# A change to a kernel

A Trainium2 kernel in raw Bass. Each change is traced through the code before it is run; then its result is given, and at the end why.

## The inputs

From the reference program:

~~~python
D_MODEL = 1024
BATCH = 1
SEQ = 512
DEPTH = 2
N_MIXERS = 2
ROPE_THETA = 10000.0
EPS = 1e-6
Q_BLOCK = 128
NEG_INF = -1e30
MAX_POS_OFFSET = 1024
DA_HEAD_DIM = 64
DA_HEADS = D_MODEL // (2 * DA_HEAD_DIM)
MLA_HEADS = 16
MLA_NOPE = 64
MLA_ROPE = 32
MLA_V = 64
MLA_Q_RANK = 384
MLA_KV_RANK = 256
N_GROUPS = 4
EXPERTS_PER_GROUP = 8
TOP_K = 2
EXPERT_FF = 256
kernel_name = "hybrid_diffattn_mla_hmoe_adaln"
~~~

The reference program's inputs, by name, type and shape:

~~~text
x: float32 [1, 512, 1024]
c: float32 [1, 1024]
positions: int32 [1, 512]
ada_w: float32 [2, 1024, 6144]
ada_b: float32 [2, 6144]
norm_mix: float32 [2, 1024]
norm_ffn: float32 [2, 1024]
da_w_qkv: float32 [1, 1024, 3072]
da_q_norm: float32 [1, 64]
da_k_norm: float32 [1, 64]
da_lambda_q1: float32 [1, 64]
da_lambda_k1: float32 [1, 64]
da_lambda_q2: float32 [1, 64]
da_lambda_k2: float32 [1, 64]
da_subln: float32 [1, 128]
da_w_o: float32 [1, 1024, 1024]
mla_w_in: float32 [1, 1024, 672]
mla_q_a_norm: float32 [1, 384]
mla_kv_a_norm: float32 [1, 256]
mla_w_uq: float32 [1, 384, 1536]
mla_w_ukv: float32 [1, 256, 2048]
mla_q_nope_norm: float32 [1, 64]
mla_q_pe_norm: float32 [1, 32]
mla_k_nope_norm: float32 [1, 64]
mla_k_pe_norm: float32 [1, 32]
mla_w_o: float32 [1, 1024, 1024]
moe_w_group: float32 [2, 1024, 4]
moe_b_group: float32 [2, 4]
moe_w_router: float32 [2, 1024, 32]
moe_b_router: float32 [2, 4, 8]
moe_w1: float32 [2, 4, 8, 1024, 256]
moe_w3: float32 [2, 4, 8, 1024, 256]
moe_w2: float32 [2, 4, 8, 256, 1024]
~~~

## The kernel

This version passes the check below. Parts that the changes do not touch are left out, as marked.

~~~python
import math
from contextlib import ExitStack
import concourse.bass as bass
from concourse import mybir
F32 = mybir.dt.float32
I32 = mybir.dt.int32
ALU = mybir.AluOpType
ACT = mybir.ActivationFunctionType
AX = mybir.AxisListType
P = 128
D = 1024
S = 512
T = S // P
C = D // P
# ... lines 15 to 19 left out
NOPE, ROPE, VD = 64, 32, 64
QK = NOPE + ROPE
MLA_H = 16
QR, KVR = 384, 256
QRC, KVC = QR // P, KVR // P
# ... lines 25 to 32 stand in the diff
NR = G + E
UNIT = 2048
# ... lines 35 to 40 stand in the diff
PI_B = 0.0019350051879882812
PI_C = TWO_PI - PI_A - PI_B
class Chain:
    def __init__(self, eng, sem):
        self.eng, self.sem, self.n = eng, sem, 0
    def link(self, instruction):
        self.n += 1
        instruction.then_inc(self.sem, 1)
        self.eng.wait_ge(self.sem, self.n)
def wait(eng, sem, value):
    if isinstance(value, int) and value <= 0:
        return
    eng.wait_ge(sem, value)
def ada_after(n):
    before = AHEAD + sum(2 if m % 3 < 2 else 1 for m in range(n))
# ... lines 56 to 82 left out
def build(nc, A, inv_da, inv_mla, out):
    stack = ExitStack()
    with stack:
        enter = stack.enter_context
        def sb(name, shape, dt=F32):
            return enter(nc.sbuf_tensor(name, shape, dt))
        sems = {}
        def sem(name):
            if name not in sems:
                sems[name] = enter(nc.semaphore("s_" + name))
            return sems[name]
        mod_d = nc.dram_tensor("mod_d", [2, 6 * D], F32)
        xn_d = [nc.dram_tensor(f"xn_d{l}", [S, D], F32) for l in range(2)]
        y_d = [nc.dram_tensor(f"y_d{l}", [2 * S, D], F32) for l in range(2)]
        tab_d = [nc.dram_tensor(f"tab_d{l}", [NSLOT, 1], I32) for l in range(2)]
        ring = sb("ring", [P, RING, UNIT])
        X = sb("X", [P, T, D])
        RA = sb("RA", [P, 4096])
        RH = sb("RH", [P, 4096])
        RV = sb("RV", [P, 4096])
        RQK = sb("RQK", [P, RING * UNIT])
        SCR = sb("SCR", [P, 4096])
        PS = sb("PS", [P, 3072])
        GM = sb("GM", [P, D])
        GF = sb("GF", [P, D])
        MR = sb("MR", [P, NH])
        ident = sb("ident", [P, P])
# ... lines 110 to 112 left out
        WGR = sb("WGR", [P, C, NR])
        RT = sb("RT", [P, T, 4, ROPE])
        small = sb("small", [P, 1088])
        idx = sb("idx", [P, 2, NPAIR], I32)
# ... lines 117 to 123 stand in the diff
            n = math.prod(shape)
            v = small[:, bump[0]:bump[0] + n]
            bump[0] += n
            assert bump[0] <= 1088
            if len(shape) == 2:
                return v.rearrange("p (a b) -> p a b", a=shape[0])
            if len(shape) == 3:
                return v.rearrange("p (a b c) -> p a b c", a=shape[0], b=shape[1])
            return v
        MODC = sm(2, 4, C)
        NRM = sm(2, 2, C)
        GC = sm(4, C)
        cc = sm(C)
# ... lines 137 to 146 left out
        lam = sm(4)
        subc = sm(1)
        qnc, knc = sm(1), sm(1)
        qan, kvan = sm(QRC), sm(KVC)
# ... lines 151 to 160 stand in the diff
            v = region[:, at:at + math.prod(shape)]
            if len(shape) == 2:
                return v.rearrange("p (a b) -> p a b", a=shape[0])
            if len(shape) == 3:
                return v.rearrange("p (a b c) -> p a b c", a=shape[0], b=shape[1])
            if len(shape) == 4:
                return v.rearrange("p (a b c d) -> p a b c d", a=shape[0], b=shape[1], c=shape[2])
            return v
# ... lines 169 to 171 left out
        OT = view(RA, 0, C, S)
# ... lines 173 to 186 left out
        xgT = [view(RV, 2048 + 1024 * b, C, P) for b in range(2)]
        ysb = [view(PS, 1024 * b, D) for b in range(2)]
        sil = view(PS, 2048, FF)
        hid = view(PS, 2048 + FF, 2, P)
        hidT = view(PS, 2048 + 2 * FF, 2, P)
        YP = [view(RH, 0, 2, D), view(RH, 2048, 2, D), view(RA, 0, 2, D), view(RA, 2048, 2, D)]
        bank = [ring, RQK[:, :].rearrange("p (s n) -> p s n", s=RING)]
        PB = [enter(nc.psum_tensor(f"PB{n}", [P, NH], F32)) for n in range(8)]
# ... lines 195 to 212 left out
        w1 = [A["moe_w1"][l].rearrange("g e (p c) f -> (g e) p (c f)", c=C) for l in range(2)]
        w3 = [A["moe_w3"][l].rearrange("g e (p c) f -> (g e) p (c f)", c=C) for l in range(2)]
        w2 = [A["moe_w2"][l].rearrange("g e (p c) d -> (g e) p (c d)", c=FF // P) for l in range(2)]
        def slots(l):
            return [(first_slot[l] + k) % RING for k in range(6)]
        block = enter(nc.Block())
        @block.sync
        def _(sp):
            def stream(l):
                for src, k, slot, held in plan[l]:
                    if held:
                        sp.wait_ge(sem(held[0]), held[1])
                    cols = src.shape[-1]
                    dst = ring[:, slot, 0:k * cols].rearrange("p (k n) -> p k n", k=k)
                    sp.dma_start(dst, src).then_inc(s_w[slot], 16)
            def experts(l, b, free, e0, e1, arrive):
                for k, (w, e) in enumerate(((w1, e0), (w1, e1), (w3, e0), (w3, e1), (w2, e0), (w2, e1))):
                    free(k)
                    src = w[l][bass.ds(e, 1)].rearrange("a p n -> p (a n)")
                    sp.dma_start(bank[b][:, slots(l)[k], :], src).then_inc(arrive(k), 16)
            def main(l, i, b):
                def free(k):
                    if isinstance(i, int) and i == 0:
                        if b == 0:
                            name, value = moe_holder[l][slots(l)[k]]
                            sp.wait_ge(sem(name), value)
                        if b == 1:
                            sp.wait_ge(sem("sc"), 32 * (l + 1))
                    else:
                        sp.wait_ge(sem(f"{'aby'[k // 2]}{l}"), 2 * i + b - 1)
                experts(l, b, free, 4 * i + 2 * b, 4 * i + 2 * b + 1,
                        lambda k: s_w[RING * b + slots(l)[k]])
            for l in range(2):
# ... lines 246 to 248 left out
                with sp.Fori(1, PAIRS // 2) as i:
                    for b in range(2):
# ... lines 251 to 262 stand in the diff
            sp.wait_ge(sem("out"), 16 * T)
        @block.tensor
        def _(pe):
            mm = nc.tensor.matmul
# ... lines 267 to 269 left out
                return ring[:, slot, :]
            def ada(u):
# ... lines 272 to 282 stand in the diff
                for t in range(T):
                    pe.wait_ge(sem("xn"), 4 * k + t + 1)
                    for c in range(C):
                        last = nc.tensor.transpose(PB[c][:, t * P:(t + 1) * P], XN[:, t, c * P:(c + 1) * P], ident[:, :])
# ... lines 287 to 364 left out
                        pe.wait_ge(sem("on"), t + 1)
# ... lines 366 to 384 left out
            def route(l):
# ... lines 386 to 394 left out
                M = view(SCR, 256, T, E)
                for t in range(T):
                    for k in range(t + 1):
                        mm(PB[1][:, t * E:(t + 1) * E], (tri if k == t else ones)[:, :], M[:, k, :], start=k == 0, stop=k == t)
# ... lines 399 to 405 stand in the diff
                for c in range(C):
                    last = nc.tensor.transpose(PB[c % 2][:, (c // 2) * P:(c // 2 + 1) * P], xg[b][:, c * P:(c + 1) * P], ident[:, :])
                last.then_inc(sem(f"xt{l}"), 1)
                arrived(0)
                pe.wait_ge(sem(f"xA{l}"), n + 1)
                pe.wait_ge(sem(f"xD{l}"), n + 1)
                for m, (o, done, read) in enumerate(((PB[2], "a", "sil"), (PB[3], "b", "hid"))):
                    if m:
# ... lines 414 to 422 stand in the diff
                for c in range(2):
                    last = nc.tensor.transpose(PB[4][:, c * P:(c + 1) * P], hid[:, c, :], ident[:, :])
# ... lines 425 to 437 stand in the diff
                    def arrived(m):
# ... lines 439 to 445 stand in the diff
                    for b in range(2):
# ... lines 447 to 456 stand in the diff
                def turn(t):
                    pe.wait_ge(sem("ln"), t + 1)
# ... lines 459 to 511 left out
                    attention(1, 8 * hb, 8 * hb + 8)
            pe.wait_ge(sem("const"), 3)
# ... lines 514 to 525 stand in the diff
            attention(0, 0, 32)
            project_out(0)
# ... lines 528 to 540 left out
        def _(act):
            fn = nc.scalar.activation
            chain = Chain(act, sem("act"))
# ... lines 544 to 550 stand in the diff
                (gnb[:, 0:DH], bc(A["da_q_norm"][0])),
                (gnb[:, DH:2 * DH], bc(A["da_k_norm"][0])),
                (gnb[:, 2 * DH:2 * DH + ROPE], bc(A["mla_q_pe_norm"][0])),
                (gnb[:, 2 * DH + ROPE:], bc(A["mla_k_pe_norm"][0])),
# ... lines 555 to 559 left out
                (qnc[0:NOPE, :], A["mla_q_nope_norm"][0].rearrange("(p c) -> p c", c=1)),
                (knc[0:NOPE, :], A["mla_k_nope_norm"][0].rearrange("(p c) -> p c", c=1)),
                (qan, A["mla_q_a_norm"][0].rearrange("(k p) -> p k", p=P)),
                (kvan, A["mla_kv_a_norm"][0].rearrange("(k p) -> p k", p=P)),
# ... lines 564 to 577 stand in the diff
            fn(view(RH, 2048, T, 48), view(RH, 0, T, 48), ACT.Sin)
            fn(view(RH, 2560, T, 48), view(RH, 0, T, 48), ACT.Sin, scale=0.5).then_inc(sem("sin"), 1)
            def norm(k):
                for t in range(T):
                    if k == 0:
                        act.wait_ge(sem("x"), 16 * T)
                    elif k == 2:
                        act.wait_ge(sem("comb"), t + 1)
# ... lines 586 to 590 left out
                    fn(view(PS, 0, D), X[:, t, :], ACT.Square, accum_out=ss[:, t:t + 1]).then_inc(sem("sq"), 1)
                    act.wait_ge(sem("sq"), 4 * k + t + 1)
                    fn(sd[:, t:t + 1], ss[:, t:t + 1], ACT.Sqrt, bias=eps, scale=1.0 / D).then_inc(sem("sd"), 1)
# ... lines 594 to 600 left out
            def root(out_, in_, scale, s):
                fn(out_, in_, ACT.Sqrt, bias=eps, scale=scale).then_inc(sem(s), 1)
            def da_project():
                def turned(m):
# ... lines 605 to 607 left out
                    src = PB[4][:, :].rearrange("p (h q) -> p h q", h=4)
                    if w == 0:
                        fn(daq[:, 4 * hb:4 * hb + 4, t * P:(t + 1) * P], src, ACT.Identity).then_inc(sem("datev"), 1)
# ... lines 611 to 615 left out
                for hb in range(2):
                    for w in range(3):
                        for t in range(T):
# ... lines 619 to 621 left out
                            if w == 2:
                                act.wait_ge(sem("daev"), n)
                                fn(V[:, t, hb * NH:(hb + 1) * NH], PB[n % 4][:, :], ACT.Identity).then_inc(sem("daev"), 1)
                            else:
                                wait(act, sem("dss"), m)
                                fn(SQ, PB[n % 4][:, :], ACT.Square).then_inc(sem("dsq"), 1)
# ... lines 628 to 632 left out
            def attention(l, i0, i1):
# ... lines 634 to 644 left out
                def turned(i):
# ... lines 646 to 649 left out
                    fn(aT[b][:, 0, 0:L], PB[4][:, 0:L], ACT.Identity).then_inc(sem("tev"), 1)
                def output(i):
                    (g, t), b, n = divmod(i, T), i % 2, 32 * l + i
                    act.wait_ge(sem("av"), n + 1)
                    fn(OTOK[:, t, g * P:(g + 1) * P], PB[6 + b][:, 0:P], ACT.Identity).then_inc(sem("oe"), 1)
# ... lines 655 to 673 left out
            def output_turn(l):
                for t in range(T):
                    m = 8 * l + 2 * t
                    for half in range(2):
                        act.wait_ge(sem("ott"), m + half + 1)
                        dst = OT[:, 4 * half:4 * half + 4, t * P:(t + 1) * P]
                        src = PB[4 + half][:, :].rearrange("p (k q) -> p k q", k=4)
                        if l == 0:
                            fn(dst, src, ACT.Identity, scale=subc).then_inc(sem("otev"), 1)
                        else:
                            fn(dst, src, ACT.Identity).then_inc(sem("otev"), 1)
            def latents():
                for t in range(T):
# ... lines 687 to 695 left out
                    fn(sd[:, 6:7], ss[:, 6:7], ACT.Sqrt, bias=eps, scale=1.0 / ROPE).then_inc(sem("lsd"), 1)
# ... lines 697 to 704 left out
            def mla():
                def turned(n):
# ... lines 707 to 709 left out
                    fn(mq[hb % 2][0:QK, :, t * P:(t + 1) * P], PB[4][0:QK, :].rearrange("p (h q) -> p h q", h=4),
                       ACT.Identity, scale=qnc[0:QK, :]).then_inc(sem("mtev"), 1)
                for hb in range(4):
                    for t in range(T):
# ... lines 714 to 721 left out
                        fn(sk, kv[:, :, 0:NOPE], ACT.Square).then_inc(sem("msq"), 1)
# ... lines 723 to 725 left out
                        fn(hsd[:, 0, 8:12], hss[:, 0, 8:12], ACT.Sqrt, bias=eps, scale=1.0 / ROPE).then_inc(sem("msd"), 1)
                        act.wait_ge(sem("my"), n + 1)
                        fn(V[:, t, hb * 256:(hb + 1) * 256].rearrange("p (h x) -> p h x", h=4), kv[:, :, NOPE:],
                           ACT.Identity).then_inc(sem("mvev"), 1)
# ... lines 730 to 733 left out
            def gate(l):
                act.wait_ge(sem("gl"), l + 1)
                v = view(SCR, 0, T, G)
                fn(v, v, ACT.Exp).then_inc(sem("gle"), 1)
                act.wait_ge(sem("el"), l + 1)
                v = view(SCR, 512, T, EPG)
                fn(v, v, ACT.Exp).then_inc(sem("ele"), 1)
            def expert_step(l, b, n, before):
                act.wait_ge(sem(f"xt{l}"), n + 1)
                wait(act, sem(f"b{l}"), before)
                for c in range(0, C, 2):
                    last = fn(xgT[b][:, c, :], PB[0][:, (c // 2) * P:(c // 2 + 1) * P], ACT.Identity,
                              bias=MODC[:, l, 2, c:c + 1], scale=GC[:, 2 * l + 1, c:c + 1])
                last.then_inc(sem(f"xA{l}"), 1)
                act.wait_ge(sem(f"a{l}"), n + 1)
                wait(act, sem(f"hid{l}"), n)
                fn(sil, PB[2][:, 0:FF], ACT.Silu).then_inc(sem(f"sil{l}"), 1)
# ... lines 751 to 774 stand in the diff
            attention(0, 0, 32)
            output_norm()
# ... lines 777 to 791 left out
        def _(dve):
# ... lines 793 to 795 left out
            tt, ts, stt, red = v.tensor_tensor, v.tensor_scalar, v.scalar_tensor_tensor, v.tensor_reduce
            def over(ap, axis, n):
                ap = ap.unsqueeze(axis)
                shape = list(ap.shape)
                shape[axis] = n
# ... lines 801 to 809 stand in the diff
            ang, kk, half = view(RH, 0, T, 48), view(RH, 512, T, 48), view(RH, 1024, T, 48)
            link(v.tensor_copy(posf, posi[:, :]))
            link(tt(ang, over(posf, 2, 48), over(invs, 1, T), ALU.mult))
            link(ts(kk, ang, 1.0 / TWO_PI, None, ALU.mult))
# ... lines 814 to 817 left out
            ts(ang, ang, math.pi * (1 - 1e-7), -math.pi * (1 - 1e-7), ALU.min, ALU.max).then_inc(sem("ang"), 1)
# ... lines 819 to 826 left out
            for tab, half_dim, at, g0 in ((DT, DH // 2, 0, 0), (RT, ROPE // 2, DH // 2, 2 * DH)):
                n = half_dim
                for w in range(2):
# ... lines 830 to 836 left out
                    link(ts(tab[:, :, 2 * w + 1, 0:n], tab[:, :, 2 * w + 1, 0:n], -1.0, None, ALU.mult))
            def ada_out(a):
# ... lines 839 to 847 stand in the diff
                    dve.wait_ge(sem("sd"), 4 * k + t + 1)
                    if t == 0 and k in (1, 3):
                        dve.wait_ge(sem("wo"), 2 * T * (k // 2 + 1))
                    if t == 0 and k == 2:
                        dve.wait_ge(sem("comb"), T)
# ... lines 853 to 862 left out
            def da_project():
                def step(hb, n12, n):
# ... lines 865 to 871 left out
                    red(hss[:, b, 0:8], SQ.rearrange("p (h x) -> p h x", h=8), AX.X, ALU.add).then_inc(sem("dss"), 1)
# ... lines 873 to 877 left out
                    src = PB[n % 4][:, :].rearrange("p (h x) -> p h x", h=8)
# ... lines 879 to 884 left out
                    tt(m2[:, :, nn:], src[:, :, 0:nn], over(sin[:, nn:], 1, 8), ALU.mult).then_inc(sem("daev"), 1)
# ... lines 886 to 888 left out
                       ALU.mult).then_inc(sem("day"), 1)
# ... lines 890 to 897 stand in the diff
                    t, b, n = i % T, i % 2, 32 * l + i
# ... lines 899 to 905 left out
                    ts(nmx[:, b], mx[:, b], -scale, None, ALU.mult).then_inc(sem("nm"), 1)
# ... lines 907 to 944 left out
            def output_norm():
                for t in range(T):
                    o = slice(8 * t, 8 * t + 8)
                    dve.wait_ge(sem("osq"), t + 1)
                    red(hss[:, 0, o], view(PS, 0, DA_H, P), AX.X, ALU.add).then_inc(sem("oss"), 1)
# ... lines 950 to 952 left out
                    tt(ot, ot, over(hrs[:, 0, o], 2, P), ALU.mult).then_inc(sem("on"), 1)
            def residual(l):
                dve.wait_ge(sem(f"gm{l}"), 16)
                for t in range(T):
                    for n in range(2):
# ... lines 958 to 960 left out
                        cols = slice(n * NH, (n + 1) * NH)
                        tt(tmp, PB[2 * t + n][:, :], GM[:, cols], ALU.mult).then_inc(sem("oev"), 1)
# ... lines 963 to 977 left out
            def gate(l):
                R = {}
                at = [0]
                def r(*shape):
                    x = view(SCR, at[0], *shape)
                    at[0] += math.prod(shape)
                    assert at[0] <= 4096
                    return x
# ... lines 986 to 991 left out
                s1 = r(T)
                LG = r(T, NR)
                sel = r(T * EPG, G)
                OH = r(T, 2, E)
# ... lines 996 to 1003 stand in the diff
                dve.wait_ge(sem("bgr"), 32 * (l + 1))
                dve.wait_ge(sem("lt"), 2 * (l + 1))
                link(v.tensor_copy(LG, PB[0][:, 0:T * NR].rearrange("p (t n) -> p t n", t=T)))
                link(red(m4, LG[:, :, 0:G], AX.X, ALU.max))
# ... lines 1008 to 1040 left out
                link(tt(s1, Wt[:, :, 0], Wt[:, :, 1], ALU.add))
                link(v.reciprocal(s1, s1))
                link(tt(s1, s1, gate_, ALU.mult))
                link(tt(Wt, Wt, over(s1, 2, 2), ALU.mult))
# ... lines 1045 to 1055 stand in the diff
                link(tt(slot, rank, ge, ALU.add))
                link(ts(base, i32f, float(CAP), None, ALU.mult))
                link(tt(slot, slot, over(base, 1, T), ALU.add))
                link(tt(tmp, OH, over(slot, 2, 2), ALU.mult))
# ... lines 1060 to 1075 stand in the diff
            def expert_step(l, b, q, n, before):
                dve.wait_ge(sem(f"xt{l}"), n + 1)
                wait(dve, sem(f"b{l}"), before)
                for c in range(1, C, 2):
                    last = ts(xgT[b][:, c, :], PB[1][:, (c // 2) * P:(c // 2 + 1) * P], GC[:, 2 * l + 1, c:c + 1],
                              MODC[:, l, 2, c:c + 1], ALU.mult, ALU.add)
                last.then_inc(sem(f"xD{l}"), 1)
                dve.wait_ge(sem(f"b{l}"), n + 1)
                dve.wait_ge(sem(f"sil{l}"), n + 1)
                wait(dve, sem(f"ht{l}"), n)
                tt(hid, sil.rearrange("p (m c) -> p c m", c=2), PB[3][:, 0:FF].rearrange("p (m c) -> p c m", c=2),
# ... lines 1087 to 1094 stand in the diff
                    for b in range(2):
# ... lines 1096 to 1113 stand in the diff
                    dve.wait_ge(sem("lsd"), t + 1)
                    v.reciprocal(rs[:, 4:7], sd[:, 4:7]).then_inc(sem("lrs"), 1)
# ... lines 1116 to 1118 left out
                    ts(LT_[:, QR:], o[1][:, 0:KVR], rs[:, 5:6], None, ALU.mult).then_inc(sem("ln"), 1)
                    src = o[1][:, KVR:KVR + ROPE].unsqueeze(1)
# ... lines 1121 to 1124 left out
            def rotate2(dst, src, cos, sin, t):
# ... lines 1126 to 1129 left out
                tt(m2[:, :, n:], src[:, :, 0:n], over(sin[:, n:], 1, 1), ALU.mult).then_inc(sem("lev"), 1)
# ... lines 1131 to 1138 left out
            def mla():
# ... lines 1140 to 1145 left out
                for hb in range(4):
                    for t in range(T):
# ... lines 1148 to 1155 left out
                        red(hss[:, 0, 4:8], sk, AX.X, ALU.add).then_inc(sem("mss"), 1)
# ... lines 1157 to 1175 left out
                            turned(n - 1)
# ... lines 1177 to 1182 stand in the diff
            da_project()
            gains(1)
# ... lines 1185 to 1202 left out
            experts(1)
            combine(1)
# ... lines 1205 to 1210 stand in the diff
            tabinit = view(RQK, 0, NSLOT // P).bitcast(I32)
            g.memset(tabinit, NOWHERE)
            g.memset(tri[:, :], 1.0).then_inc(sem("pool"), 1)
            pool.wait_ge(sem("pool"), 1)
            g.affine_select(out=ident[:, :], in_=ident[:, :], compare_op=ALU.not_equal, fill=1.0, base=0,
                            pattern=[[-1, P]], channel_multiplier=1).then_inc(sem("const"), 1)
            g.affine_select(out=tri[:, :], in_=tri[:, :], compare_op=ALU.is_gt, fill=0.0, base=0,
                            pattern=[[1, P]], channel_multiplier=-1).then_inc(sem("const"), 1)
            g.affine_select(out=mneg[:, :], in_=mneg[:, :], compare_op=ALU.is_ge, fill=NEG, base=0,
                            pattern=[[-1, P]], channel_multiplier=1).then_inc(sem("const"), 1)
# ... lines 1221 to 1285 stand in the diff
            def layer(l):
                for t in range(T):
# ... lines 1288 to 1295 left out
                g.affine_select(out=lt, in_=lt, compare_op=ALU.is_gt, fill=0.0, base=0,
                                pattern=[[1, E], [-1, E]], channel_multiplier=0).then_inc(sem("lt"), 1)
# ... lines 1298 to 1306 left out
                with nc.allow_non_contiguous_dma(reason="the slot table"):
                    pool.dma_start(idx[:, 0, :], tab_d[l][:, :].rearrange("(n p) o -> p (n o)", p=P)).then_inc(sem("tabl"), 16)
                pool.wait_ge(sem("xg0"), l + 1)
                def gather(b, q, n, before):
                    wait(pool, sem(f"xt{l}"), before)
                    wait(pool, sem(f"gath{l}{b}"), 16 * q)
                    pool.wait_ge(sem("idx"), l + 1)
                    g.tensor_copy(ci[:, b:b + 1], idx[:, 1, bass.ds(n, 1)]).then_inc(sem(f"gi{l}"), 1)
                    pool.wait_ge(sem(f"gi{l}"), n + 1)
                    settle()
                    pool.wait_ge(sem("xd"), 16 * T * (l + 1))
                    pool.indirect_dma_start(xg[b], None, xn_d[l][:, :],
                                            bass.IndirectOffsetOnAxis(ap=ci[:, b:b + 1], axis=0), bounds_check=last_token,
                                            oob_is_err=False).then_inc(sem(f"gath{l}{b}"), 16)
                def scatter(b, q, n):
                    wait(pool, sem(f"scat{l}{b}"), 16 * q)
# ... lines 1323 to 1329 stand in the diff
                                            ysb[b], None, bounds_check=last_pair, oob_is_err=False).then_inc(sem(f"scat{l}{b}"), 16)
                def turn(i):
# ... lines 1332 to 1334 left out
                half = PAIRS // 2
# ... lines 1336 to 1338 left out
                with pool.Fori(1, half - 1) as i:
                    turn(i)
                for b in range(2):
# ... lines 1342 to 1354 stand in the diff
                if l == 0:
                    router_weights(1)
                    pool.wait_ge(sem("comb"), T)
# ... lines 1358 to 1364 stand in the diff
        "mla_k_nope_norm", "mla_k_pe_norm", "mla_w_o", "moe_w_group", "moe_b_group", "moe_w_router",
        "moe_b_router", "moe_w1", "moe_w3", "moe_w2"]
def kernel(**inputs):
# ... lines 1368 to 1371 left out
    arrays, A = {}, {}
    for name in _INS:
        a = np.ascontiguousarray(inputs[name])
        arrays["in_" + name] = a
        A[name] = nc.dram_tensor("in_" + name, a.shape, mybir.dt.from_np(a.dtype), kind="ExternalInput").ap()
# ... lines 1377 to 1385 left out
~~~

## The check

Each version is built for the chip and then run in the instruction-level simulator with its race detector on. The run must end, and the outputs must be finite and agree with the reference within bounds. A version can fail by a data race, a semaphore race, a deadlock, NaN or inf, wrong values, a read of memory that it has not written, or a refusal by the build. The simulator fills memory that was never written with NaN and refuses most reads of bytes that still belong to an earlier tile.

## Change 1, to the kernel above

~~~diff
--- before.py
+++ after.py
@@ -25,8 +25,9 @@
 G, EPG, E, FF = 4, 8, 32, 256
 CAP = 64
 PAIRS = E // 2
-OVER = 2 * S // CAP - 1
-TAILS = (OVER + 1) // 2
+OVER = 2 * CAP
+LEVELS = -(-(S - CAP) // OVER)
+TAILS = 2 * S // CAP
 NPAIR = PAIRS + TAILS
 NSLOT = NPAIR * P
 NOWHERE = 1 << 20
@@ -35,6 +36,7 @@
 AHEAD = 8
 RING = 6
 NH = 512
+MOD_VECTORS = ((0, 1), (1,), (0,))
 MAGIC = 1.5 * 2.0 ** 23
 TWO_PI = 2 * math.pi
 PI_A = 6.28125
@@ -117,7 +119,7 @@
         ci = sb("ci", [P, 4], I32)
         pid = sb("pid", [P, T, 2], I32)
         sloti = sb("sloti", [P, T, 2], I32)
-        CTL = sb("CTL", [1, 1 + 2 * TAILS], I32)
+        CTL = sb("CTL", [1, 1 + TAILS], I32)
         posi = sb("posi", [P, T], I32)
         bump = [0]
         def sm(*shape):
@@ -151,10 +153,10 @@
         posf = sm(T)
         invs = sm(DH // 2 + ROPE // 2)
         Wt = sm(T, 2)
-        th = sm(7)
+        th = sm(LEVELS)
         i8 = sm(EPG)
         i32f = sm(E)
-        i16f = sm(2 * TAILS)
+        i16f = sm(TAILS)
         bgr = sm(NR)
         gnb = RV[:, 1024:1024 + 2 * DH + 2 * ROPE]
         def view(region, at, *shape):
@@ -251,12 +253,14 @@
                         main(l, i, b)
                 sp.wait_ge(sem("ctl"), l + 1)
                 tails = sp.value_load(CTL[0:1, 0:1], min_val=0, max_val=TAILS)
-                with sp.Fori(0, TAILS) as j:
-                    with sp.If(j < tails):
-                        e0 = sp.value_load(CTL[0:1, bass.ds(2 * j + 1, 1)], min_val=0, max_val=E - 1)
-                        e1 = sp.value_load(CTL[0:1, bass.ds(2 * j + 2, 1)], min_val=0, max_val=E - 1)
-                        experts(l, 1, lambda k: sp.wait_ge(sem(f"y{l}"), PAIRS + j) if k == 0 else None,
-                                e0, e1, lambda k: sem(f"wt{l}"))
+                with sp.Fori(0, TAILS // 2) as i:
+                    for b in range(2):
+                        with sp.If(2 * i + b < tails):
+                            e = sp.value_load(CTL[0:1, bass.ds(2 * i + b + 1, 1)], min_val=0, max_val=E - 1)
+                            for m, (w, done) in enumerate(((w1, "a"), (w3, "b"), (w2, "y"))):
+                                sp.wait_ge(sem(f"{done}{l}"), PAIRS + 2 * i + b - 1)
+                                sp.dma_start(bank[b][:, slots(l)[2 * m], :],
+                                             w[l][bass.ds(e, 1)].rearrange("a p n -> p (a n)")).then_inc(sem(f"wt{l}{b}"), 16)
             for t in range(T):
                 sp.wait_ge(sem("comb"), T + t + 1)
                 sp.dma_start(out[t * P:(t + 1) * P, :], X[:, t, :]).then_inc(sem("out"), 16)
@@ -272,11 +276,22 @@
                 w = take(0, "ada", u)
                 a, c = divmod(u, C)
                 if c == 0:
+                    if a > 1:
+                        columns(a - 1)
                     wait(pe, sem("mr"), a - 1)
                 for j in range(4):
                     last = mm(PB[5 + a % 2][32 * j:32 * j + 32, :], condr[:, c, :], w[:, j * NH:(j + 1) * NH],
                               start=c == 0, stop=c == C - 1)
                 last.then_inc(sem("ada"), 1)
+            def columns(a):
+                pe.wait_ge(sem("mr"), a + 1)
+                wait(pe, sem("mc"), a)
+                for v in MOD_VECTORS[a % 3]:
+                    for c in range(C):
+                        for j in range(2):
+                            last = mm(PB[7][64 * j:64 * j + 64, v * C + c:v * C + c + 1], MR[:, c:NH:C],
+                                      ident[:, 64 * v + 32 * j:64 * v + 32 * j + 1], start=True, stop=True)
+                last.then_inc(sem("mcp"), 1)
             def transpose_x(k):
                 if k in (1, 3):
                     pe.wait_ge(sem("oev"), 8 * (k // 2 + 1))
@@ -399,7 +414,7 @@
                 for k in range(T):
                     last = mm(PB[1][:, T * E:(T + 1) * E], ones[:, :], M[:, k, :], start=k == 0, stop=k == T - 1)
                 last.then_inc(sem("rank"), 1)
-            def expert_step(l, b, q, n, wb, arrived):
+            def expert_step(l, b, q, n, arrived, tiles):
                 pe.wait_ge(sem(f"gath{l}{b}"), 16 * (q + 1))
                 wait(pe, sem(f"xA{l}"), n)
                 wait(pe, sem(f"xD{l}"), n)
@@ -414,9 +429,9 @@
                         arrived(1)
                     wait(pe, sem(f"{read}{l}"), n)
                     for c in range(C):
-                        for e in range(2):
-                            last = mm(o[CAP * e:CAP * (e + 1), 0:FF], xgT[b][:, c, CAP * e:CAP * (e + 1)],
-                                      bank[wb][:, slots(l)[2 * m + e], c * FF:(c + 1) * FF], start=c == 0, stop=c == C - 1)
+                        for s0, s1, e in tiles:
+                            last = mm(o[s0:s1, 0:FF], xgT[b][:, c, s0:s1],
+                                      bank[b][:, slots(l)[2 * m + e], c * FF:(c + 1) * FF], start=c == 0, stop=c == C - 1)
                     last.then_inc(sem(f"{done}{l}"), 1)
                 pe.wait_ge(sem(f"hid{l}"), n + 1)
                 wait(pe, sem(f"hT{l}"), n)
@@ -425,13 +440,12 @@
                 last.then_inc(sem(f"ht{l}"), 1)
                 arrived(2)
                 pe.wait_ge(sem(f"hT{l}"), n + 1)
-                wait(pe, sem(f"yA{l}"), n)
                 wait(pe, sem(f"yD{l}"), n)
                 for m in range(2):
                     for c in range(2):
-                        for e in range(2):
-                            last = mm(PB[5 + m][CAP * e:CAP * (e + 1), :], hidT[:, c, CAP * e:CAP * (e + 1)],
-                                      bank[wb][:, slots(l)[4 + e], c * D + m * NH:c * D + (m + 1) * NH], start=c == 0, stop=c == 1)
+                        for s0, s1, e in tiles:
+                            last = mm(PB[5 + m][s0:s1, :], hidT[:, c, s0:s1],
+                                      bank[b][:, slots(l)[4 + e], c * D + m * NH:c * D + (m + 1) * NH], start=c == 0, stop=c == 1)
                 last.then_inc(sem(f"y{l}"), 1)
             def experts(l):
                 def step(i, b):
@@ -439,7 +453,7 @@
                         for e in range(2):
                             s = RING * b + slots(l)[2 * m + e]
                             pe.wait_ge(s_w[s], 16 * (moe_fills[l][s] + 1) + 16 * i)
-                    expert_step(l, b, i, 2 * i + b, b, arrived)
+                    expert_step(l, b, i, 2 * i + b, arrived, ((0, CAP, 0), (CAP, 2 * CAP, 1)))
                 for b in range(2):
                     step(0, b)
                 with pe.Fori(1, PAIRS // 2) as i:
@@ -447,10 +461,11 @@
                         step(i, b)
                 pe.wait_ge(sem("ctl"), l + 1)
                 tails = pe.value_load(CTL[0:1, 0:1], min_val=0, max_val=TAILS)
-                with pe.Fori(0, TAILS) as j:
-                    with pe.If(j < tails):
-                        pe.wait_ge(sem(f"wt{l}"), 96 * j + 96)
-                        expert_step(l, 0, PAIRS // 2 + j, PAIRS + j, 1, lambda m: None)
+                with pe.Fori(0, TAILS // 2) as i:
+                    for b in range(2):
+                        with pe.If(2 * i + b < tails):
+                            pe.wait_ge(sem(f"wt{l}{b}"), 48 * i + 48)
+                            expert_step(l, b, PAIRS // 2 + i, PAIRS + 2 * i + b, lambda m: None, ((0, OVER, 0),))
             def latents():
                 us = [take(1, "in", u) for u in range(3)]
                 W = QR + KVR + ROPE
@@ -514,12 +529,14 @@
             pe.wait_ge(sem("cond"), 1)
             for u in range(AHEAD):
                 ada(u)
-            pe.wait_ge(sem("mr"), 1)
+            columns(0)
+            pe.wait_ge(sem("mc"), 1)
             transpose_x(0)
             pe.wait_ge(sem("hA"), 4)
             pe.wait_ge(sem("hD"), 4)
             da_project()
-            pe.wait_ge(sem("mr"), 6)
+            columns(5)
+            pe.wait_ge(sem("mc"), 6)
             pe.wait_ge(sem("datev"), 16)
             pe.wait_ge(sem("daev"), 24)
             pe.wait_ge(sem("pool"), 5)
@@ -544,7 +561,6 @@
             def bc(v, n=P):
                 return v.partition_broadcast(n)
             loads = [
-                (cc, A["c"][0].rearrange("(p c) -> p c", c=C)),
                 (posi[:, :], A["positions"][0].rearrange("(t p) -> p t", p=P)),
                 (NRM[:, 0], A["norm_mix"].rearrange("l (p c) -> p l c", c=C)),
                 (NRM[:, 1], A["norm_ffn"].rearrange("l (p c) -> p l c", c=C)),
@@ -564,14 +580,16 @@
                 (invs[:, 0:DH // 2], bc(inv_da)),
                 (invs[:, DH // 2:], bc(inv_mla)),
             ]
+            with nc.allow_non_contiguous_dma(reason="short vectors"):
+                act.dma_start(cc, A["c"][0].rearrange("(p c) -> p c", c=C)).then_inc(sem("c"), 16)
+            for t in range(T):
+                act.dma_start(X[:, t, :], A["x"][0, t * P:(t + 1) * P, :]).then_inc(sem("x"), 16)
+            act.wait_ge(sem("c"), 16)
+            fn(cc, cc, ACT.Silu).then_inc(sem("silc"), 1)
             for dst, src in loads:
                 with nc.allow_non_contiguous_dma(reason="short vectors"):
                     act.dma_start(dst, src).then_inc(sem("in"), 16)
             assert len(loads) == N_IN
-            for t in range(T):
-                act.dma_start(X[:, t, :], A["x"][0, t * P:(t + 1) * P, :]).then_inc(sem("x"), 16)
-            act.wait_ge(sem("in"), 16 * N_IN)
-            fn(cc, cc, ACT.Silu).then_inc(sem("silc"), 1)
             act.wait_ge(sem("lams"), 1)
             fn(lam[:, 0:2], lam[:, 0:2], ACT.Exp).then_inc(sem("lame"), 1)
             act.wait_ge(sem("ang"), 1)
@@ -751,24 +769,18 @@
                 act.wait_ge(sem(f"ht{l}"), n + 1)
                 wait(act, sem(f"y{l}"), n)
                 fn(hidT, PB[4][:, 0:2 * P].rearrange("p (a q) -> p a q", a=2), ACT.Identity).then_inc(sem(f"hT{l}"), 1)
-                act.wait_ge(sem(f"y{l}"), n + 1)
-            def expert_out(l, b, q):
-                wait(act, sem(f"scat{l}{b}"), 16 * q)
-                fn(ysb[b][:, 0:NH], PB[5][:, :], ACT.Identity).then_inc(sem(f"yA{l}"), 1)
             def experts(l):
                 for b in range(2):
                     expert_step(l, b, b, b - 1)
-                    expert_out(l, b, 0)
                 with act.Fori(1, PAIRS // 2) as i:
                     for b in range(2):
                         expert_step(l, b, 2 * i + b, 2 * i + b - 1)
-                        expert_out(l, b, i)
                 act.wait_ge(sem("ctl"), l + 1)
                 tails = act.value_load(CTL[0:1, 0:1], min_val=0, max_val=TAILS)
-                with act.Fori(0, TAILS) as j:
-                    with act.If(j < tails):
-                        expert_step(l, 0, PAIRS + j, PAIRS + j)
-                        expert_out(l, 0, PAIRS // 2 + j)
+                with act.Fori(0, TAILS // 2) as i:
+                    for b in range(2):
+                        with act.If(2 * i + b < tails):
+                            expert_step(l, b, PAIRS + 2 * i + b, PAIRS + 2 * i + b - 1)
             norm(0)
             modulate(0)
             da_project()
@@ -801,9 +813,9 @@
                 return ap.broadcast_to(shape)
             v.memset(eps, EPS).then_inc(sem("dve"), 1)
             chain.n += 1
-            dve.wait_ge(sem("in"), 16 * N_IN)
             dve.wait_ge(sem("silc"), 1)
             v.tensor_copy(condr, over(cc, 2, 32)).then_inc(sem("cond"), 1)
+            dve.wait_ge(sem("in"), 16 * N_IN)
             lp = view(RV, 0, 2, DH)
             link(tt(lp, lamv[:, 0:4:2], lamv[:, 1:4:2], ALU.mult))
             red(lam[:, 0:2], lp, AX.X, ALU.add).then_inc(sem("lams"), 1)
@@ -839,9 +851,15 @@
                 dve.wait_ge(sem("ada"), 8 * a + 8)
                 dve.wait_ge(sem("ab"), 64 * (a + 1))
                 tt(MR[:, :], MR[:, :], PB[5 + a % 2][:, :], ALU.add).then_inc(sem("mr"), 1)
+            def columns_out(a):
+                l, gr = divmod(a, 3)
+                dve.wait_ge(sem("mcp"), a + 1)
+                for v_ in MOD_VECTORS[gr]:
+                    last = v.tensor_copy(MODC[:, l, gr + v_ if gr < 2 else 3], PB[7][:, v_ * C:(v_ + 1) * C])
+                last.then_inc(sem("mc"), 1)
             def gains(k):
                 l, w = divmod(k, 2)
-                dve.wait_ge(sem("mc"), 16 * (4 * l + 2 * w + 2))
+                dve.wait_ge(sem("mc"), 3 * l + 2 * w + 1)
                 stt(GC[:, k], MODC[:, l, 2 * w + 1], 1.0, NRM[:, w, l], ALU.add, ALU.mult).then_inc(sem("gc"), 1)
             def norm(k):
                 for t in range(T):
@@ -890,8 +908,11 @@
                 for n in range(24):
                     step(*divmod(n, 12), n)
                     for u in ada_after(n):
+                        if u % C == 0 and u > AHEAD:
+                            columns_out(u // C - 1)
                         if u % C == C - 1:
                             ada_out(u // C)
+                columns_out(5)
             def attention(l, i0, i1):
                 scale = DH ** -0.5 if l == 0 else QK ** -0.5
                 def maxima(i):
@@ -996,8 +1017,8 @@
                 tmp = r(T, 2, E)
                 rank, slot, slotf = r(T, E), r(T, E), r(T, 2)
                 cnt, extra, cum, base, ge = r(E), r(E), r(E), r(E), r(T, E)
-                cmp7 = r(E, 7)
-                tailf = r(1 + 2 * TAILS)
+                cmp = r(E, LEVELS)
+                tailf = r(1 + TAILS)
                 at[0] = 2816
                 lt = r(E, E)
                 dve.wait_ge(sem("lg"), l + 1)
@@ -1045,11 +1066,11 @@
                 dve.wait_ge(sem("rank"), l + 1)
                 link(v.tensor_copy(rank, PB[1][:, 0:T * E].rearrange("p (t e) -> p t e", t=T)))
                 link(v.tensor_copy(cnt, PB[1][:, T * E:(T + 1) * E]))
-                link(tt(cmp7, over(cnt, 2, 7), over(th, 1, E), ALU.is_gt))
-                link(red(extra, cmp7, AX.X, ALU.add))
+                link(tt(cmp, over(cnt, 2, LEVELS), over(th, 1, E), ALU.is_gt))
+                link(red(extra, cmp, AX.X, ALU.add))
                 link(tt(lt, lt, over(extra, 1, E), ALU.mult))
                 link(red(cum, lt, AX.X, ALU.add))
-                link(ts(base, cum, float(CAP), float(E * CAP - CAP), ALU.mult, ALU.add))
+                link(ts(base, cum, float(OVER), float(E * CAP - CAP), ALU.mult, ALU.add))
                 link(stt(base, i32f, -float(CAP), base, ALU.mult, ALU.add))
                 link(ts(ge, rank, float(CAP), None, ALU.is_ge))
                 link(tt(ge, ge, over(base, 1, T), ALU.mult))
@@ -1060,16 +1081,14 @@
                 link(red(slotf, tmp, AX.X, ALU.add))
                 v.tensor_copy(sloti[:, :, :], slotf).then_inc(sem("slot"), 1)
                 link(tt(extra, extra, cum, ALU.add))
-                o16 = view(SCR, 2816, 2 * TAILS, E)
-                o16b = view(SCR, 2816 + 2 * TAILS * E, 2 * TAILS, E)
-                link(tt(o16, over(i16f, 2, E), over(cum, 1, 2 * TAILS), ALU.is_ge))
-                link(tt(o16b, over(i16f, 2, E), over(extra, 1, 2 * TAILS), ALU.is_lt))
+                o16 = view(SCR, 2816, TAILS, E)
+                o16b = view(SCR, 2816 + TAILS * E, TAILS, E)
+                link(tt(o16, over(i16f, 2, E), over(cum, 1, TAILS), ALU.is_ge))
+                link(tt(o16b, over(i16f, 2, E), over(extra, 1, TAILS), ALU.is_lt))
                 link(tt(o16, o16, o16b, ALU.mult))
-                link(tt(o16, o16, over(i32f, 1, 2 * TAILS), ALU.mult))
+                link(tt(o16, o16, over(i32f, 1, TAILS), ALU.mult))
                 link(red(tailf[:, 1:], o16, AX.X, ALU.add))
-                link(ts(cmp7[:, 0, 0:1], extra[:, E - 1:E], 1.0, None, ALU.mult))
-                link(tt(o16[:, 0, 0:TAILS], i16f[:, 0:2 * TAILS:2], cmp7[:, 0, 0:1].broadcast_to([P, TAILS]), ALU.is_lt))
-                link(red(tailf[:, 0:1], o16[:, 0, 0:TAILS], AX.X, ALU.add))
+                link(v.tensor_copy(tailf[:, 0:1], extra[:, E - 1:E]))
                 v.tensor_copy(CTL[:, :], tailf[0:1, :]).then_inc(sem("ctl"), 1)
                 dve.wait_ge(sem("tabl"), 16 * (l + 1))
                 ts(idx[:, 1, :], idx[:, 0, :], 1, None, ALU.logical_shift_right).then_inc(sem("idx"), 1)
@@ -1087,8 +1106,12 @@
                    ALU.mult).then_inc(sem(f"hid{l}"), 1)
                 dve.wait_ge(sem(f"y{l}"), n + 1)
                 wait(dve, sem(f"scat{l}{b}"), 16 * q)
-                v.tensor_copy(ysb[b][:, NH:], PB[6][:, :]).then_inc(sem(f"yD{l}"), 1)
+                for m in range(2):
+                    cols = slice(m * NH, (m + 1) * NH)
+                    last = tt(ysb[b][:, cols], PB[5 + m][:, :], GF[:, cols], ALU.mult)
+                last.then_inc(sem(f"yD{l}"), 1)
             def experts(l):
+                dve.wait_ge(sem(f"gf{l}"), 16)
                 for b in range(2):
                     expert_step(l, b, 0, b, b - 1)
                 with dve.Fori(1, PAIRS // 2) as i:
@@ -1096,18 +1119,16 @@
                         expert_step(l, b, i, 2 * i + b, 2 * i + b - 1)
                 dve.wait_ge(sem("ctl"), l + 1)
                 tails = dve.value_load(CTL[0:1, 0:1], min_val=0, max_val=TAILS)
-                with dve.Fori(0, TAILS) as j:
-                    with dve.If(j < tails):
-                        expert_step(l, 0, PAIRS // 2 + j, PAIRS + j, PAIRS + j)
+                with dve.Fori(0, TAILS // 2) as i:
+                    for b in range(2):
+                        with dve.If(2 * i + b < tails):
+                            expert_step(l, b, PAIRS // 2 + i, PAIRS + 2 * i + b, PAIRS + 2 * i + b - 1)
             def combine(l):
-                dve.wait_ge(sem(f"gf{l}"), 16)
                 for t in range(T):
                     dve.wait_ge(sem(f"yl{t}"), 16 * (l + 1))
                     y = YP[t]
-                    link(ts(y[:, 0], y[:, 0], Wt[:, t, 0:1], None, ALU.mult))
-                    link(stt(y[:, 0], y[:, 1], Wt[:, t, 1:2], y[:, 0], ALU.mult, ALU.add))
-                    link(tt(y[:, 0], y[:, 0], GF[:, :], ALU.mult))
-                    tt(X[:, t, :], X[:, t, :], y[:, 0], ALU.add).then_inc(sem("comb"), 1)
+                    link(stt(X[:, t, :], y[:, 0], Wt[:, t, 0:1], X[:, t, :], ALU.mult, ALU.add))
+                    stt(X[:, t, :], y[:, 1], Wt[:, t, 1:2], X[:, t, :], ALU.mult, ALU.add).then_inc(sem("comb"), 1)
             def latents():
                 for t in range(T):
                     o = [PB[2 * (t % 2)], PB[2 * (t % 2) + 1]]
@@ -1177,6 +1198,7 @@
                     turned(hb * T + T - 1)
                     attention(1, 8 * hb, 8 * hb + 8)
             ada_out(0)
+            columns_out(0)
             gains(0)
             norm(0)
             modulate(0)
@@ -1205,6 +1227,12 @@
         @block.gpsimd
         def _(pool):
             g = nc.gpsimd
+            def bias_rows(a):
+                l, gr = divmod(a, 3)
+                for j in range(4):
+                    n = (4 * gr + j) * NH
+                    pool.dma_start(MR[32 * j:32 * j + 32, :], A["ada_b"][l, n:n + NH].partition_broadcast(32)).then_inc(sem("ab"), 16)
+            bias_rows(0)
             g.memset(ones[:, :], 1.0)
             g.memset(ident[:, :], 0.0)
             g.memset(mneg[:, :], 0.0)
@@ -1221,65 +1249,43 @@
             g.iota(pid[:, :, :], [[2 * P, T], [1, 2]], base=0, channel_multiplier=2)
             g.iota(i8, [[1, EPG]], base=0, channel_multiplier=0, allow_small_or_imprecise_dtypes=True)
             g.iota(i32f, [[1, E]], base=0, channel_multiplier=0, allow_small_or_imprecise_dtypes=True)
-            g.iota(i16f, [[1, 2 * TAILS]], base=0, channel_multiplier=0, allow_small_or_imprecise_dtypes=True)
-            g.iota(th, [[CAP, 7]], base=CAP, channel_multiplier=0, allow_small_or_imprecise_dtypes=True).then_inc(sem("pool"), 1)
+            g.iota(i16f, [[1, TAILS]], base=0, channel_multiplier=0, allow_small_or_imprecise_dtypes=True)
+            g.iota(th, [[OVER, LEVELS]], base=CAP, channel_multiplier=0, allow_small_or_imprecise_dtypes=True).then_inc(sem("pool"), 1)
             pool.wait_ge(sem("pool"), 2)
             g.memset(qnc[NOPE:QK, :], 1.0)
             g.memset(knc[NOPE:QK, :], 1.0).then_inc(sem("pool"), 1)
-            for l in range(2):
-                pool.dma_start(tab_d[l][:, :].rearrange("(p n) o -> p (n o)", p=P), tabinit).then_inc(sem("tabi"), 16)
             def router_weights(l):
                 with nc.allow_non_contiguous_dma(reason="narrow router weights"):
                     pool.dma_start(WGR[:, :, 0:G], A["moe_w_group"][l].rearrange("(p c) n -> p c n", c=C)).then_inc(sem("wgr"), 16)
                     pool.dma_start(WGR[:, :, G:], A["moe_w_router"][l].rearrange("(p c) n -> p c n", c=C)).then_inc(sem("wgr"), 16)
                     pool.dma_start(bgr[:, 0:G], A["moe_b_group"][l].partition_broadcast(P)).then_inc(sem("bgr"), 16)
                     pool.dma_start(bgr[:, G:], A["moe_b_router"][l].rearrange("g e -> (g e)").partition_broadcast(P)).then_inc(sem("bgr"), 16)
-            def bias_rows(a):
-                l, gr = divmod(a, 3)
-                wait(pool, sem("mo"), 16 * a)
-                for j in range(4):
-                    n = (4 * gr + j) * NH
-                    pool.dma_start(MR[32 * j:32 * j + 32, :], A["ada_b"][l, n:n + NH].partition_broadcast(32)).then_inc(sem("ab"), 16)
-            columns = [0]
-            def column(dst, l, w):
-                src = mod_d[l, w * D:(w + 1) * D].rearrange("(p c) -> p c", c=C)
-                with nc.allow_non_contiguous_dma(reason="a vector by partition"):
-                    pool.dma_start(dst, src).then_inc(sem("mc"), 16)
-                columns[0] += 1
-                pool.wait_ge(sem("mc"), 16 * columns[0])
             def gate_row(l, w):
                 dst, s = (GM, f"gm{l}") if w == 2 else (GF, f"gf{l}")
                 pool.dma_start(dst[:, :], mod_d[l, w * D:(w + 1) * D].partition_broadcast(P)).then_inc(sem(s), 16)
             def mod_group(a):
                 l, gr = divmod(a, 3)
                 pool.wait_ge(sem("mr"), a + 1)
-                pool.dma_start(mod_d[l, gr * 2 * D:(gr + 1) * 2 * D].rearrange("(j n) -> j n", j=4),
-                               MR[0:P:32, :]).then_inc(sem("mo"), 16)
-                pool.wait_ge(sem("mo"), 16 * (a + 1))
+                if gr:
+                    pool.dma_start(mod_d[l, gr * 2 * D:(gr + 1) * 2 * D].rearrange("(j n) -> j n", j=4),
+                                   MR[0:P:32, :]).then_inc(sem("mo"), 16)
+                    pool.wait_ge(sem("mo"), 16 * (2 * l + gr))
+                pool.wait_ge(sem("mcp"), a + 1)
                 if a < 5:
                     bias_rows(a + 1)
-                if gr == 0:
-                    column(MODC[:, l, 0], l, 0)
-                    column(MODC[:, l, 1], l, 1)
-                elif gr == 1:
-                    column(MODC[:, l, 2], l, 3)
-                    if l == 0:
-                        gate_row(0, 2)
-                else:
-                    column(MODC[:, l, 3], l, 4)
-                    if l == 0:
-                        gate_row(0, 5)
+                if l == 0 and gr:
+                    gate_row(0, 3 * gr - 1)
             last_token, last_pair = pool.to_reg(S - 1), pool.to_reg(2 * S - 1)
-            bias_rows(0)
-            router_weights(0)
-            mod_group(0)
+            for l in range(2):
+                pool.dma_start(tab_d[l][:, :].rearrange("(p n) o -> p (n o)", p=P), tabinit).then_inc(sem("tabi"), 16)
             pool.wait_ge(sem("tabi"), 32)
             pool.wait_ge(sem("pool"), 3)
             g.memset(dak[0][64:P, :, :], 0.0).then_inc(sem("pool"), 1)
             pool.wait_ge(sem("pool"), 4)
             g.memset(dak[1][0:64, :, :], 0.0).then_inc(sem("pool"), 1)
             pool.wait_ge(sem("pool"), 5)
-            for a in range(1, 6):
+            router_weights(0)
+            for a in range(6):
                 mod_group(a)
             def settle():
                 pool.sem_inc(sem("pool_turns"), 1)
@@ -1323,7 +1329,6 @@
                     pool.wait_ge(sem("idx"), l + 1)
                     g.tensor_copy(ci[:, 2 + b:3 + b], idx[:, 0, bass.ds(n, 1)]).then_inc(sem(f"si{l}"), 1)
                     pool.wait_ge(sem(f"si{l}"), n + 1)
-                    pool.wait_ge(sem(f"yA{l}"), n + 1)
                     pool.wait_ge(sem(f"yD{l}"), n + 1)
                     settle()
                     pool.indirect_dma_start(y_d[l][:, :], bass.IndirectOffsetOnAxis(ap=ci[:, 2 + b:3 + b], axis=0),
@@ -1342,13 +1347,18 @@
                     scatter(b, half - 1, PAIRS - 2 + b)
                 pool.wait_ge(sem("ctl"), l + 1)
                 tails = pool.value_load(CTL[0:1, 0:1], min_val=0, max_val=TAILS)
-                with pool.Fori(0, TAILS) as j:
-                    with pool.If(j < tails):
-                        gather(0, half + j, PAIRS + j, PAIRS + j)
-                        scatter(0, half + j, PAIRS + j)
-                pool.wait_ge(sem(f"scat{l}1"), 16 * half)
-                pool.wait_ge(sem(f"scat{l}0"), tails * 16 + 16 * half)
-                settle()
+                with pool.Fori(0, TAILS // 2) as i:
+                    for b in range(2):
+                        with pool.If(2 * i + b < tails):
+                            gather(b, half + i, PAIRS + 2 * i + b, PAIRS + 2 * i + b - 1)
+                            scatter(b, half + i, PAIRS + 2 * i + b)
+                for b in range(2):
+                    pool.wait_ge(sem(f"scat{l}{b}"), 16 * half)
+                with pool.Fori(0, TAILS // 2) as i:
+                    for b in range(2):
+                        with pool.If(2 * i + b < tails):
+                            pool.wait_ge(sem(f"scat{l}{b}"), 16 * (half + i) + 16)
+                            settle()
                 for t in range(T):
                     pool.dma_start(YP[t], y_d[l][2 * t * P:2 * (t + 1) * P, :]
                                    .rearrange("(p k) n -> p k n", k=2)).then_inc(sem(f"yl{t}"), 16)
@@ -1358,7 +1368,7 @@
                     gate_row(1, 5)
             layer(0)
             layer(1)
-N_IN = 19
+N_IN = 18
 _INS = ["x", "c", "positions", "ada_w", "ada_b", "norm_mix", "norm_ffn", "da_w_qkv", "da_q_norm", "da_k_norm",
         "da_lambda_q1", "da_lambda_k1", "da_lambda_q2", "da_lambda_k2", "da_subln", "da_w_o", "mla_w_in",
         "mla_q_a_norm", "mla_kv_a_norm", "mla_w_uq", "mla_w_ukv", "mla_q_nope_norm", "mla_q_pe_norm",
~~~

### Trace

1. Hunks in order.
- Constants: `OVER` 15→128, `LEVELS`=ceil(448/128)=4, `TAILS` 8→16 (one expert each), so `NPAIR` 24→32 and `NSLOT` 3072→4096.
- `CTL`, `i16f`: rewritten at the same size; `th`: resized.
- SP tails: weights go to `bank[b]`, semaphores `wt{l}{b}`.
- PE: `columns` writes PB[7] and signals `mcp`; expert tiles are parametrised; `yA` is gone.
- ACT: `c` and `X` load first; `expert_out` removed.
- DVE: `columns_out` signals `mc`; routing arithmetic changes; PB[5] and PB[6] are both evacuated times GF; `combine` is shorter.
- Pool: bias rows move early, column DMAs go, tails alternate b, final scatter waits change, `N_IN`=18.

2. Space. `idx` grows from 192 to 256 bytes per partition; `CTL` stays at 17 words. In bytes: ring 49152, X 16384, RA/RH/RV/SCR 65536, RQK 49152, PS 12288, GM and GF 8192, MR 2048, ident 512, WGR 8·36·4=1152, RT 2048, small 4352, idx 256, and ci/pid/sloti/CTL/posi 164. That is 211236, plus hidden lines 110-112. If those are three [P,P] constants (`tri`, `ones`, `mneg`), the total is 212772, against about 208 KiB. It fits narrowly, rounding of the three small tensors included. The used part of `small` shrinks by 3 words; the tensor keeps its size.

3. Do the slots address correctly? For rank ≥ 64, slot = rank + 128·cum + 2048 − 64 − 64e + 64e = 2048 + 128·cum + (rank − 64), and PAIRS·P = 2048. `th` is 64, 192, 320, 448, so a count of 65..192 gives one tail and 512 gives four. The most tails overall is 15 (fifteen experts at 65 use 975 of 1024), under 16. `extra[:, E-1]` is read after `extra + cum`, hence it is the total. `o16` and `o16b` use 512 words each, as before.

4. Is the column matmul right? The old layout is vec[p·8+c]. MR rows 32q hold chunk q of 512. For vector v and half j, `MR[:, c:NH:C]` is [128,64] and the one-hot ident column 64v+32j selects chunk 2v+j. The output is 64 partitions at 64j, whose element r is chunk[8r+c], matching p=64j+r. Partition start 64 is a legal column tile. Every matmul has `start=True`, which per the Trainium skill's PSUM page clears bits and not data, so neighbouring columns survive. `columns_out` maps gr 0 to MODC 0 and 1, gr 1 v=1 to 2, gr 2 to 3. `const` is awaited before `cond` on PE, so ident is written.

5. PB[7] conflicts. `transpose_x(0)` writes PB[7] after `mc`≥1. `hA`, `hD` ≥ 4 precede `da_project`, so its readers are finished before `columns(1)`. `columns(a)` waits for `mc`≥a. Attention waits for `mc`≥6. The bank is handed over by semaphores each time.

6. MR reuse and deadlock. `bias_rows(a+1)` follows `mcp`≥a+1 and, for gr>0, `mo`≥16·(2l+gr): 16, 32, 48, 64, matching four DMAs. From `ada_after`, n=4 carries u=15 and 16. PE runs ada(15), then `columns(1)` waits for mr≥2; DVE finishes step 4, runs `ada_out(1)`, then `columns_out(1)`. `ab`≥128 needs Pool's `mod_group(0)`, which needs mr and mcp of 1, already given by `columns(0)`. n=9 carries u=23 and 24 in the same order. PE's and ACT's inner order in `da_project` is partly left out; the printed lines show no cycle.

7. `gains`: mc thresholds are 1, 3, 4, 6 for k=0..3, and each covers the groups it reads. `mod_d` group 0 is no longer written; the printed `gate_row` calls read only w=2 and w=5, which lie in groups 1 and 2.

8. Early loads. Silu waits for `c`; DVE copies `cc` after `silc`, then waits for 18 `in` loads before `lamv`. ACT waits for `lams`, which follows that wait. One list entry is removed, so 19→18 agrees.

9. Expert outputs. PB[5] and PB[6] are now read by DVE alone; PE waits for `yD`≥n, and the scatter waits for `yD`≥n+1. ACT dropped `y`≥n+1, but hidT's overwrite still has `wait(act, sem(f"y{l}"), n)`. GF is ordered by `gf{l}` before the loop, and the printed layer tail waits for `comb` before `gate_row(1,5)`. In `combine`, X += w0·y0, then w1·y1, is linear and linked. One PSUM input per tensor_tensor is legal.

10. Tail handshake, i=0. b=0 is n=16: SP waits for a, b, y ≥ 15, so step 14, the last reader of bank 0, is done. b=1 is n=17, threshold 16, step 15 done. At i=7, b=1, the threshold is 30, so step 29 is done. Each step adds 48 to `wt{l}{b}` and PE waits for 48i+48; refill waits for the previous step's `a`, which follows that wait, so the count cannot be met early. Xg reuse waits for `xt`≥n−1; xgT for `b`≥n−1. The M=128 tile [0:128] fits one bank.

11. Final Pool waits: both scat semaphores ≥128, then 16·(8+i)+16 for each taken tail. All scatters are covered. `settle` is skipped with zero tails, but the completion waits themselves order y_d.

12. Ring against layer 1. Does `stream(1)` overwrite `bank[0]`, which is the ring, while an even tail reads it? Old tails used bank 1 only. SP issues the three tail DMAs without waiting for their use, and then reaches `stream(1)`, guarded by `sp.wait_ge(sem(held[0]), held[1])`. The value comes from `plan`, whose lines 195-212 are left out and unchanged. A hold on `comb` would order it; a hold on a fixed step count would not once a tail is taken. The printed lines do not decide this.

13. Weighing. Routing, column transposition, bank hand-over and tail counts close on printed lines. The riskiest access is the even tail's weights in the ring, ordered only by `held`, whose values are unseen; if it fails, the result would be a data race. With no fault established, the forecast is a pass with a substantial reserve for that place.

Verdict before the run: it passes the check (chance of passing: 60 in 100).

### Result

The version failed with a data race.

~~~text
RaceCondition: Single-core race (core 0)
WRITE(RQK) without proper synchronization with prior op READ(RQK) that updates s_tabi to 32, but this WRITE only waited on s_tabi >= 0. The prior op is SDMA packets on SWDGE queue 0 (qPoolDynamic) engines 0,1,2,3,4,5,6,7,8,9,10,11,12,13,14,15 (#5 on engine 0).
Prior Instruction I-8204 :  PL DMACopy out=[dt.int32@tab_d1_set:[[32, 128], [1, 32]]] in=[dt.int32@RQK_set:[[12288, 128], [1, 32]]] queue=qPoolDynamic mode=Copy oob_is_err=True cce_op=AluOpType.bypass single_packet=False ant_dge_precooked=False  update:S[s_tabi]+=16
Current Instruction I-4178 : ACT Activation wait:S[s_dat]>=1 out=[dt.float32@RQK_set:[[12288, 128], [512, 4], [1, 128]]] in=[dt.float32@PB4_set:[[512, 128], [1, 512]], 0, 1, 0] func=ActivationFunctionType.Identity  update:S[s_datev]++1
~~~

## Trying a fix

The message says the ACT Activation from PB4 into RQK, updating `s_datev` after `s_dat` >= 1, is unordered with the Pool DMA reading RQK into `tab_d1`, the second of two that bring `s_tabi` to 32. `tabinit` is RQK's first 32 words, and the `daq` copy starts there. Before the change, these DMAs preceded the `column` DMAs on the Pool queue; a later packet's write follows an earlier one's read in each ring, and `gains` waited for their `mc`. Now DVE raises `mc` in `columns_out`, so only Pool waits for `tabi`. A repair must put `tabi` >= 32 before every write to RQK in `da_project`. PE's entry to it does so through `dat` and the projections, likely covering left-out key writers also. Pool's `dak` memsets already wait.

~~~diff
--- before.py
+++ after.py
@@ -535,4 +535,5 @@
             pe.wait_ge(sem("hA"), 4)
             pe.wait_ge(sem("hD"), 4)
+            pe.wait_ge(sem("tabi"), 32)
             da_project()
             columns(5)
~~~

PE signals `dat` only after both table DMAs have completed, so ACT's copy inherits `tabi` >= 32. Pool reaches those DMAs after its own memsets and iotas, with no wait on PE, so no cycle arises, and no space is added. The run stopped early: the even tails' weights in the ring against `stream(1)`, whose held values are not printed, remain the main risk, and the tight tail handshake adds some. Chance of passing: 62 in 100.

The patched version passed the check.

The run confirms that PE's wait for `tabi` ≥ 32 orders the table DMAs' reads before ACT's copy; the patched version was not run on a chip. The patch cures the fault and keeps the change. It gives up the overlap of layer 0's first projection matmuls with DMAs still pending. The same wait on ACT before its `da_project()` would also order the reported write. That PE's wait covers left-out key writers remains a guess. The try asked for more than is needed: only the writes that touch the 32 words per partition read by the table DMAs must follow those reads, not every write to RQK in `da_project`.

## Why change 1 failed

The rule is the one on the DMA page of the Trainium skill: within one queue of one engine, a later descriptor's completion means that earlier ones have finished reading. Before the change, `bias_rows(0)` also stood behind the table DMAs, and DVE's `ab` wait gave a second such path.

On a chip the ordering is equally absent: a late DMA would copy projection values into the slot table. The long adaLN phase makes this improbable (not run).

The trace in hindsight. No step visited the `tab_d` DMAs. Step 1 reduced the Pool hunk to "bias rows move early, column DMAs go" and missed that `pool.dma_start(tab_d[l]...` moved behind `bias_rows(0)`. Step 6 checked `bias_rows` for deadlock and counts, and did not ask what else a removed or moved DMA had ordered.

The printed code offered the clue: Pool waits for `tabi` ≥ 32 before it clears `dak`, so the region is reused by the projection. Listing what `column` and its `mc` wait had ordered would have exposed the gap.

Step 12's doubt about even tails in the ring is no shown fault: the patched version has the same lines and passed. The byte sum of step 2 and the counts of steps 3, 6 and 10 recount correctly.

To carry over. When DMAs on a shared queue are moved or replaced by engine work, list each earlier DMA whose source was protected only by a later DMA's semaphore on that queue, and check who next writes that source.
